# A change to a kernel

A Trainium2 kernel in raw Bass. Each change is traced through the code before it is run; then its result is given, and at the end why.

## The inputs

From the reference program:

~~~python
D_MODEL = 1024
BATCH = 1
SEQ = 256
DEPTH = 1
D_MIX = D_MODEL
ATTN_WIDTH = D_MIX // 2
N_DIFF_HEADS = 4
DIFF_HEAD_DIM = ATTN_WIDTH // (2 * N_DIFF_HEADS)
DIFF_V_DIM = 2 * DIFF_HEAD_DIM
ATTN_QK = N_DIFF_HEADS * 2 * DIFF_HEAD_DIM
POOL_WIDTH = D_MIX - ATTN_WIDTH
POOL_WINDOWS = (2, 4, 8, 16)
N_POOL_GROUPS = len(POOL_WINDOWS)
POOL_GROUP_DIM = POOL_WIDTH // N_POOL_GROUPS
D_IN_PROJ = 2 * ATTN_QK + ATTN_WIDTH + POOL_WIDTH
ROPE_THETA = 500000.0
ROPE_DIM = DIFF_HEAD_DIM // 4
Q_BLOCK = 128
N_EXPERTS = 32
TOP_K = 4
D_EXPERT = D_MODEL
SWIGLU_LIMIT = 7.0
SWIGLU_ALPHA = 1.702
MOE_BLOCK = 128
PLE_DIM = 256
EPS = 1e-6
N_Q_HEADS = 8
N_KV_HEADS = 2
GROUP = N_Q_HEADS // N_KV_HEADS
HEAD_DIM = 64
ROT_DIM = HEAD_DIM // 4
WINDOW = 128
ATTN_BLOCK = 128
ATTN_WIDTH_2 = N_Q_HEADS * HEAD_DIM
KV_WIDTH = N_KV_HEADS * HEAD_DIM
HGRN_HEADS = 4
HGRN_KEY_DIM = 128
HGRN_VAL_DIM = 128
HGRN_KEY_WIDTH = HGRN_HEADS * HGRN_KEY_DIM
HGRN_WIDTH = HGRN_HEADS * HGRN_VAL_DIM
def setup_inputs(seed=0):
    out = dict(first_inputs(seed))
    for name, value in second_inputs(seed + 1).items():
        if name != "x":
            out[name + "_2"] = value
    return out
def setup_inputs(seed=0):
    import zlib
    import numpy as np
    out = dict(_drawn_inputs(seed))
    spreads = {}
    factors = {'lam_k2': 5.372,
     'b_gate': 3.732,
     'b_up': 8.0,
     'b_down': 6.212,
     'ple_gate_norm': 6.747,
     'ple_post_norm': 5.24,
     'norm1_w_2': 4.134,
     'q_norm_w_2': 8.0,
     'k_norm_w_2': 7.299,
     'attn_sinks_2': 200.0,
     'hgrn_lower_bounds_2': 2.836,
     'hgrn_norm_w_2': 20.326,
     'b_router_group_2': 64.0,
     'b_router_expert_2': 64.0,
     'norm2_w_2': 8.0,
     'w_router_group_2': 3.638,
     'w_router_expert_2': 3.527,
     'w_gate_experts_2': 3.305,
     'w_up_experts_2': 3.115,
     'w_down_experts_2': 3.111}
    for name, (base, spread) in spreads.items():
        noise = np.random.default_rng([zlib.crc32(name.encode()), seed]).standard_normal(out[name].shape)
        drawn = base * np.exp(spread * noise) if base else spread * noise
        out[name] = __import__('jax').numpy.asarray(drawn.astype(out[name].dtype))
    for name, factor in factors.items():
        out[name] = (out[name] * factor).astype(out[name].dtype)
    return out
~~~

## The kernel

This version passes the check below. Parts that the changes do not touch are left out, as marked.

~~~python
import math
from contextlib import ExitStack
import numpy as np
import concourse.bass as bass
from concourse import mybir
from concourse.bass import ds
F32 = mybir.dt.float32
I32 = mybir.dt.int32
BF16 = mybir.dt.bfloat16
ALU = mybir.AluOpType
ACT = mybir.ActivationFunctionType
X = mybir.AxisListType.X
P = 128
T = 256
TT = T // P
D = 1024
# ... lines 17 to 19 left out
E = 32
# ... lines 21 to 24 left out
SLOTS = 6
SLOT = 4096
ROPE_THETA = 500000.0
ROT = 16
LEVELS = 7
LAMBDA_INIT = 0.8 - 0.6 * math.exp(-0.3 * 0)
# ... lines 31 to 37 stand in the diff
    sems = {}
    def sem(name):
        if name not in sems:
            sems[name] = ctx.enter_context(nc.semaphore(name))
        return sems[name]
    def sb(name, shape, dt=F32):
        return ctx.enter_context(nc.sbuf_tensor(name, shape, dt))
    with ctx:
        ring = sb("ring", [P, SLOTS, SLOT])
        h = sb("h", [P, TT, D])
        both_x = sb("both_x", [P, 2 * TT * D])
        xs = both_x[:, 0:TT * D].rearrange("p (a n) -> p a n", a=TT)
        xT = both_x[:, TT * D:2 * TT * D].rearrange("p (c t) -> p c t", t=T)
        Z = sb("Z", [P, TT, 4864])
        scr = sb("scr", [P, 9216])
        ps = ctx.enter_context(nc.psum_tensor("ps", [P, 8, 512], F32))
        ident = sb("ident", [P, P])
        zeros = sb("zeros", [P, P])
        ones = sb("ones", [P, P])
        mask_own = sb("mask_own", [P, 2 * P])
        mask_win = sb("mask_win", [P, 2 * P])
        tri = sb("tri", [P, P])
        pair = sb("pair", [P, LEVELS - 1, P // 2])
        iota = sb("iota", [P, CAP])
        sel = sb("sel", [P, E + 1])
        pcol = sb("pcol", [P, 1])
        thr = sb("thr", [P, sum(ROUNDS) - 2])
        gcol = sb("gcol", [P, 5, DC])
        gchunk = sb("gchunk", [P, 4, DC])
        sel2 = sb("sel2", [P, 36])
        freq = sb("freq", [P, ROT // 2])
        posi = sb("posi", [P, 2 * TT], I32)
        posf = sb("posf", [P, 2 * TT])
        ang = sb("ang", [P, 4, 8])
        red = sb("red", [P, 2, 4, 8])
        trig = sb("trig", [P, 2, 4, 8])
        qkw = sb("qkw", [P, 2, 64])
        qkw2 = sb("qkw2", [P, 2, 64])
        lams = sb("lams", [P, 4, 64])
        subln = sb("subln", [P, P])
        brt = sb("brt", [P, E])
        brt2 = sb("brt2", [P, 36])
        sinks = sb("sinks", [P, 8])
# ... lines 81 to 86 stand in the diff
            return ps[:, k, :]
        ss, ms, rt, rstd = (st[:, 2 * k:2 * k + 2] for k in range(4))
        qss, qms, qrt, qrs = (st[:, 8 + 32 * k:40 + 32 * k] for k in range(4))
        lam = st[:, 136:144]
        qkT = scr[:, 0:2048].rearrange("p (g t) -> p g t", t=T)
        sq = scr[:, 0:2048].rearrange("p (a n) -> p a n", a=TT)
# ... lines 93 to 105 left out
        moe = Z[:, 1, :]
        wrt = moe[:, 0:256].rearrange("p (c e) -> p c e", c=DC)
        wrt2 = Z[:, 0, 4096:4608].rearrange("p (c e) -> p c e", c=DC)
        act_g2, act_t2, act_h2 = (Z[:, 0, 4096 + P * k:4096 + P * (k + 1)] for k in range(3))
        xT_flat = xT[:, :, :].rearrange("p c t -> p (c t)")
        parts = (xT_flat[:, 1536:1792], Z[:, 0, 4608:4864])
        STRIPS = (4, 2)
        hT = xs[:, :, :].rearrange("p a n -> p (a n)").rearrange("p (c t) -> p c t", t=T)
# ... lines 114 to 117 left out
        logit = moe[:, 288:360].rearrange("p (a e) -> p a e", a=TT)
        msk, gat, eqs, pre = (moe[:, 360 + 64 * k:424 + 64 * k].rearrange("p (a e) -> p a e", a=TT) for k in range(4))
        rank = moe[:, 616:1128].rearrange("p (a r) -> p a r", a=TT)
        top = moe[:, 1128:1144].rearrange("p (a k) -> p a k", a=TT)
        few = moe[:, 1144:1256]
        one_hot = moe[:, 1256:1384].rearrange("p (a s) -> p a s", a=TT)
        gated = moe[:, 1384:1640].rearrange("p (a n) -> p a n", a=TT)
        back = moe[:, 1640:1896]
        picked = moe[:, 1896:2408]
        hid = moe[:, 2408:2920]
# ... lines 128 to 137 stand in the diff
        X_DVE = {name: n + 1 for n, name in enumerate(("one_hot", "picked", "min", "clip", "prod", "hidden", "gated"))}
        X_ACT = {name: n + 1 for n, name in enumerate(("rows", "sigmoid", "hid", "y"))}
        def cols(name, lo, n):
            src = w[name][0].rearrange("(p c) n -> p c n", p=P)
            return src[:, :, lo:lo + n], src.shape[1], n
# ... lines 143 to 146 left out
        homes = [ring[:, s, :] for s in range(SLOTS)] + [scr[:, 0:SLOT], scr[:, SLOT:2 * SLOT], Z[:, 0, 0:SLOT], both_x[:, :]]
        def slot(s, c, n):
            return homes[s][:, 0:c * n].rearrange("p (c n) -> p c n", c=c)
# ... lines 150 to 153 left out
                  (chunks(W2, 0, 512), 6), (chunks(W2, 512, 256), 8), (chunks(W2, 768, 512), 10),
                  (chunks(W2, 1280, 512), 12), (chunks(W2, 1792, 512), 14), (chunks(W2, 2304, 512), 16),
                  (chunks(W2, 2816, 512), 18), (chunks(W2, 3328, 512), 20), (chunks(W2, 3840, 512), 22),
                  (chunks(W2, 4352, 512), 24), ((w["w_branch_attn_2"][0].rearrange("(k i d) n -> k d i n", k=2, i=4), 4, 1024), 28),
                  (cols("w_branch_hgrn_2", 0, 1024), 32), (cols("w_out_2", 0, 512), 34), (cols("w_out_2", 512, 512), 36)]
# ... lines 159 to 166 stand in the diff
        UPS = ("w_up", "w_up_experts_2")
# ... lines 168 to 187 stand in the diff
                pieces = []
                for name in (GATES[0], UPS[0]):
                    v = src(name, "a (p c) n -> p (a c n)")
                    pieces += [v[:, 0:SLOT], v[:, SLOT:2 * SLOT]]
                v = src(DOWNS[0], "a (j p c) n -> p j (a c n)", j=2)
                pieces += [v[:, 0, :], v[:, 1, :]]
# ... lines 194 to 200 stand in the diff
        AHEAD = ("one_hot", "picked", "rows", "gathered", "turned")
        STEPS = {"act": ["rows", "sigmoid", "back", "hid", "y"], "pe": ["gathered", "turned", "back", "hid", "scattered"]}
        def count(k, q, who, step, p):
            if q[0] == "m":
                before = 0 if k == 0 else E + 1 if step in AHEAD else E
# ... lines 206 to 213 left out
        def stage(eng, k, q, n, name):
            used = sem(f"used{k + 1}" if q[0] == "m" else f"over_used{k}")
            eng.wait_ge(used, n * PER[k] + (LAST[k][name] + 1))
        def middle_full(i):
            s = i % SLOTS
            return full[s], 16 * (1 + IN_FIRST + i // SLOTS + 1)
        p_tok = xT_flat[:, 0:512].rearrange("p (a n) -> p a n", a=TT)
        pT = xT_flat[:, 512:1024].rearrange("p (c t) -> p c t", t=T)
        w_p = xs[:, :, :]
# ... lines 223 to 231 left out
        q_e, k_e = xs[:, 0, :], xs[:, 1, :]
# ... lines 233 to 239 left out
        totals, at = [fg], 0
        for level in range(LEVELS - 1):
            n = T * 4 >> (level + 1)
            totals.append(hq[:, at:at + n])
            at += n
        full = [sem(f"slot_full{s}") for s in range(SLOTS + 4)]
        block = ctx.enter_context(nc.Block())
        @block.sync
        def _(sp):
# ... lines 249 to 251 left out
            for s, (src, c, n) in enumerate(front):
                per = c // FRONT_PIECES[s]
                for part in range(FRONT_PIECES[s]):
                    r = slice(part * per, (part + 1) * per)
                    sp.dma_start(slot(s, c, n)[:, r, :], src[:, r, :]).then_inc(sem("first_half") if s == part == 0 else full[s], 16)
# ... lines 257 to 263 left out
            for k, name in enumerate(("ffn_norm", "norm2_w_2", "ple_gate_norm", "norm1_w_2")):
                late(gchunk[:, k, :], w[name][0].rearrange("(c p) -> p c", p=P))
            for k, name in enumerate(("q_norm_w_2", "k_norm_w_2")):
# ... lines 267 to 275 left out
            def fill_first():
                for i, home, src in expert_loads(0, E - 1, 0):
                    if home < 4:
                        sp.wait_ge(sem("proj"), 2 * home + 2)
                    else:
                        sp.wait_ge(sem("mix_ready"), 4)
                    sp.dma_start(homes[home], src).then_inc(full[home], 16)
                for i, home, src in expert_loads(0, E - 2, 1):
                    if i < 2:
                        sp.wait_ge(sem("out1"), 2 * home - 6)
                    else:
# ... lines 287 to 302 stand in the diff
                        if home < SLOTS:
                            sp.wait_ge(sem("dense2"), last_use[home])
                        else:
# ... lines 306 to 312 stand in the diff
                            sp.wait_ge(sem("used2"), freed_by(i))
                        if at == E - 1 and i > 0:
                            half = SLOT // 2
                            sp.dma_start(homes[home][:, 0:half], src[:, 0:half]).then_inc(sem(f"last_half{i}"), 16)
                            sp.dma_start(homes[home][:, half:SLOT], src[:, half:SLOT]).then_inc(full[home], 16)
                        else:
                            sp.dma_start(homes[home], src).then_inc(full[home], 16)
                for e in range(3, 7):
                    fill_expert(e, e, lambda i: 3 * e + i - (9 if 3 * e + i < 19 else 8))
                with sp.Fori(1, (E - 5) // TRIPLE) as n:
                    for u in range(TRIPLE):
                        fill_expert(n * TRIPLE + (4 + u), 7 + u, lambda i: n * 9 + (3 * (4 + u) + i - 8))
                fill_expert(E - 1, E - 1, lambda i: 3 * (E - 1) + i - 8)
            def fill_leftover(k):
                sp.wait_ge(sem("list"), k + 1)
                n = sp.value_load(lst[0:1, 0:1], min_val=0, max_val=NLIST)
                with sp.If(n > 0):
                    with sp.Fori(0, n) as i:
                        e = sp.value_load(lst[0:1, ds(i + 1, 1)], min_val=0, max_val=E - 1)
                        sp.wait_ge(sem(f"over_used{k}"), i * PER[k])
                        sp.wait_ge(sem(f"used{k + 1}"), PER[k] * E)
                        for i_piece, home, src in expert_loads(k, e, 0):
                            sp.dma_start(homes[home], src).then_inc(sem(f"over_full{k}_{i_piece}"), 16)
                    sp.wait_ge(sem(f"over_used{k}"), n * PER[k])
# ... lines 337 to 343 stand in the diff
                    sp.wait_ge(sem("used1"), last_in_first[s] + 1)
                else:
                    sp.wait_ge(sem("dense2"), middle[i - SLOTS][1])
                if i == ATTN_PIECE:
                    sp.dma_start(slot(s, c, n)[0:64], src[0]).then_inc(sem("attn_half"), 16)
                    sp.dma_start(slot(s, c, n)[64:P], src[1]).then_inc(full[s], 16)
                    continue
                sp.dma_start(slot(s, c, n), src).then_inc(full[s], 16)
            last_use = [max(x[1] for x in middle[s::SLOTS]) for s in range(SLOTS)]
# ... lines 353 to 360 left out
        def _(pool):
# ... lines 362 to 391 left out
            for g, win in enumerate((2, 4, 8, 16)):
# ... lines 393 to 412 left out
            for part in range(3):
                for i, name in enumerate(("b_gate", "b_up")):
# ... lines 415 to 445 left out
        def _(act):
            def load(dst, src, name="small_loaded"):
                act.dma_start(dst, src, allow_slow_non_contiguous=src.shape[-1] * src.ap[-1][0] != src.shape[-1]).then_inc(sem(name), 16)
            def norm(k, ready):
                for a in range(TT):
                    ready(a)
                    dump = {A_NORM: xs[:, a, :], F_NORM: f_squares[a], N2_NORM: n2_squares[a]}.get(k, squares_out[:, a, :])
# ... lines 453 to 457 left out
            for k, name in enumerate(("positions", "positions_2")):
# ... lines 459 to 463 left out
            for k, name in enumerate(("q_norm", "k_norm")):
                small(qkw[:, k, :], w[name][0].partition_broadcast(P))
            for k, name in enumerate(("lam_q1", "lam_k1", "lam_q2", "lam_k2")):
# ... lines 467 to 521 left out
            def experts(k, ready):
# ... lines 523 to 537 left out
                def sigmoid(q, p, n):
# ... lines 539 to 541 left out
                    else:
                        stage(act, k, q, n, "gate_up")
# ... lines 544 to 551 left out
                def leave_y(q, p, n):
                    stage(act, k, q, n, "down")
                    act.copy(y[:, 0:(512, 256)[k]], bank((7, 5)[k])[:, 0:(512, 256)[k]]).then_inc(done_by(q, "act", "y"), 1)
                def leave_rows(q, p):
                    after(act, k, q, "pe", "gathered", p)
                    act.copy(rows[k], bank(6)[:, 0:(512, 256)[k]]).then_inc(done_by(q, "act", "rows"), 1)
                q = f"m{k}_"
                leave_rows(q, 0)
                if k == 0:
                    def chained(p):
                        sigmoid(q, p, p)
                        leave_back(q, p)
                        leave_rows(q, p + 1)
                        leave_hid(q, p)
                        leave_y(q, p, p)
                    with act.Fori(0, EMB_AT) as p:
                        chained(p)
                    act.wait_ge(sem("p_turned"), 1)
                    act.copy(pT, bank(5).rearrange("p (c t) -> p c t", c=2)).then_inc(sem("p_copied"), 1)
                    for a in range(TT):
                        act.wait_ge(sem("emb_copied"), a + 1)
                        act.activation((Z[:, 0, 3072:4096], xs[:, 1, :])[a], emb[a], ACT.Square,
                                       accum_out=qss[:, a:a + 1]).then_inc(sem("emb_sumsq"), 1)
                    act.wait_ge(sem("mean_sq"), EMB_NTH)
                    act.activation(qrt[:, 0:2], qms[:, 0:2], ACT.Sqrt).then_inc(sem("root"), 1)
                    with act.Fori(EMB_AT, EXTRA_AT) as p:
                        chained(p)
                    p = EXTRA_AT
                    act.wait_ge(sem("x_pe"), X_PE["gathered"])
                    act.copy(rows[0][:, 0:256], bank(6)[:, 0:256]).then_inc(sem("x_act"), 1)
# ... lines 582 to 584 left out
                    act.activation(x_t, x_g, ACT.Sigmoid, scale=1.702).then_inc(sem("x_act"), 1)
                    leave_hid(q, p)
                    act.wait_ge(sem("x_pe"), X_PE["hid"])
                    act.copy(x_hid, bank(6)[:, 0:256]).then_inc(sem("x_act"), 1)
                    act.wait_ge(sem("x_pe"), X_PE["down"])
                    act.copy(y[:, 0:512], bank(7)).then_inc(done_by(q, "act", "y"), 1)
                    leave_rows(q, p + 1)
                    act.wait_ge(sem("used1"), 6 * p + 6)
                    act.copy(x_back, bank(5)[:, 256:512])
                    for t in range(4):
                        r, c = 64 * (t // 2), 256 * (t % 2)
                        last = act.copy(x_y[r:r + 32, c:c + 256], bank(5)[32 * t:32 * (t + 1), 0:256])
                    last.then_inc(sem("x_act"), 1)
                    with act.Fori(EXTRA_AT + 1, E) as p:
                        chained(p)
                else:
                    with act.Fori(0, E - 1) as p:
# ... lines 602 to 613 left out
                with act.If(n > 0):
                    with act.Fori(0, n) as p:
# ... lines 616 to 629 left out
            def leave_gate(b):
                a, n = b // 2, b % 2
                act.wait_ge(sem("dense2"), b + 1)
                act.activation(xs[:, a, 512 * n:512 * (n + 1)], bank(b), ACT.Sigmoid, scale=rstd[:, a:a + 1]).then_inc(sem("ple_gate"), 1)
# ... lines 634 to 660 left out
            act.activation(xs[:, 0, :], hq, ACT.Sigmoid).then_inc(sem("q_sig"), 1)
# ... lines 662 to 668 left out
            for a, sc in enumerate((sA0, sA1)):
# ... lines 670 to 690 left out
        def _(dve):
# ... lines 692 to 697 left out
            def norm(k):
# ... lines 699 to 702 left out
                for a in range(TT):
                    ts(xs[:, a, :], h[:, a, :], rstd[:, a:a + 1], None, ALU.mult).then_inc(sem("norm_xs"), 1)
# ... lines 705 to 716 left out
            def rope(view, which, ngroup):
# ... lines 718 to 723 left out
                for k, (x, y) in enumerate(((t1, cos), (t2, sin), (t2, cos), (t1, sin))):
# ... lines 725 to 745 left out
            for f, shift in enumerate((0.0, 0.25)):
# ... lines 747 to 802 left out
            for a in range(TT):
                dve.wait_ge(sem("pool_y"), a + 1)
                tt(xs[:, a, 512:1024], bank(4 + a), pscale, ALU.mult).then_inc(sem("mix_ready"), 1)
# ... lines 806 to 820 left out
            for a in range(TT):
                tt(xs[:, a, 0:512].rearrange("p (g d) -> p g d", d=P), o[:, 4 * a:4 * a + 4, :],
# ... lines 823 to 839 left out
            def experts(k):
# ... lines 841 to 953 left out
                fits, start, before, first, below = (few[0:E, c:c + 1] for c in (18, 24 if k == 0 else 18, 25, 26, 27))
# ... lines 955 to 969 left out
                if k == 0:
                    step(dve.tensor_copy(few[0:E, 24:26], bank(7)[0:E, 400:402]))
                    dve.wait_ge(sem("listing_dve"), 1)
                    step(stt(out=first, in0=before, scalar=0.0, in1=fits, op0=ALU.is_equal, op1=ALU.mult))
                    step(ts(below, before, 1.0, None, ALU.min))
                    step(tt(start, start, below, ALU.subtract))
                    step(tt(extra, extra, first, ALU.subtract))
# ... lines 977 to 987 left out
                if k == 0:
                    chosen, found = row[:, 33:34], row[:, 34:35]
                    own, gap, place, rank_of = (row[:, c:c + 1] for c in (35, 36, 37, 38))
                    by_place, moved = order_row[:, 0, 0:E + 1], order_row[:, 1, 0:E + 1]
                    step(ts(own, found, -float(E - 1 - EXTRA_AT), float(E - 1 - EXTRA_AT), ALU.mult, ALU.add))
                    step(tt(own, own, chosen, ALU.add))
                    ts(rank_of, own, float(E - NO_RANK), found, ALU.add, ALU.mult)
                    step(ts(gap, own, -1.0, float(E - 1 - EXTRA_AT), ALU.mult, ALU.add))
                    step(ts(place, own, -float(E - 1), None, ALU.add))
                    step(ts(by_place, iota[0:1, 0:E + 1], float(E - 1), -1.0, ALU.min, ALU.mult))
                    step(ts(moved, by_place, place, gap, ALU.is_equal, ALU.mult))
                    step(stt(out=moved, in0=moved, scalar=float(E - 1), in1=by_place, op0=ALU.add, op1=ALU.add))
                    step(dve.tensor_copy(moved[:, EXTRA_AT:EXTRA_AT + 1], own))
# ... lines 1001 to 1009 left out
                if k == 0:
                    dve.wait_ge(sem("list"), 1)
                    def at(p):
                        return dve.value_load(lst[0:1, ds(p + ORDER, 1)], min_val=0, max_val=E - 1)
                    def chained(p):
                        own_e, next_e = at(p), at(p + 1)
                        gate(q, p, own_e, own_e)
                        choose(q, next_e)
                        activate(q, p, p)
                        choose_bias(q, next_e)
                        leave(q, p)
                        gather(q, p + 1)
                    def chained_with_extra(p):
                        def x_done(ins):
                            ins.then_inc(sem("x_dve"), 1)
                        own_e, next_e = at(p), at(p + 1)
# ... lines 1026 to 1033 left out
                        x_done(tt(x_picked.rearrange("p (c j s) -> p c j s", **by_chunk),
# ... lines 1035 to 1039 left out
                        dve.wait_ge(sem("used1"), 6 * p + 4)
                        x_done(ts(x_g, bank(6)[:, 0:256], 7.0, None, ALU.min))
                        x_done(ts(x_h, bank(6)[:, 256:512], 7.0, -7.0, ALU.min, ALU.max))
                        leave(q, p)
                        dve.wait_ge(sem("x_dve"), X_DVE["clip"])
                        x_done(stt(out=x_h, in0=x_h, scalar=1.0, in1=x_g, op0=ALU.add, op1=ALU.mult))
                        dve.wait_ge(sem("x_dve"), X_DVE["prod"])
                        dve.wait_ge(sem("x_act"), X_ACT["sigmoid"])
                        x_done(tt(x_h, x_h, x_t, ALU.mult))
# ... lines 1049 to 1057 left out
                    with dve.Fori(0, EMB_AT) as p:
                        chained(p)
# ... lines 1060 to 1062 left out
                    dve.wait_ge(sem("emb_sumsq"), 2)
# ... lines 1064 to 1069 left out
                    with dve.Fori(EMB_AT, EXTRA_AT) as p:
                        chained(p)
                    chained_with_extra(EXTRA_AT)
                    with dve.Fori(EXTRA_AT + 1, E) as p:
                        chained(p)
                    after(dve, k, q, "dve", "picked", E)
                else:
                    def chained(p, ahead=True):
                        gate(q, p, p, p)
                        if ahead:
                            choose(q, p + 1)
                        activate(q, p, p)
                        if ahead:
                            gather(q, p + 1)
                    with dve.Fori(0, E - 1) as p:
                        chained(p)
                    chained(E - 1, False)
# ... lines 1087 to 1089 left out
                with dve.If(n > 0):
                    with dve.Fori(0, n) as p:
# ... lines 1092 to 1129 left out
            def embed(b):
                dve.wait_ge(sem("ple_gate"), b + 1)
                e = emb[b // 2][:, 512 * (b % 2):512 * (b % 2 + 1)]
                step(tt(e, e, half(xs, b), ALU.mult))
# ... lines 1134 to 1183 left out
            step(tt(hq, hq, xs[:, 0, :], ALU.mult))
# ... lines 1185 to 1199 left out
            for a, sc in enumerate((sA0, sA1)):
# ... lines 1201 to 1210 left out
            def level(k):
# ... lines 1212 to 1214 left out
                whole = totals[k].rearrange("p (b two) -> p b two", two=2)
                n = whole.shape[1]
                if k < LEVELS - 1:
                    dve.tensor_tensor(totals[k + 1], whole[:, :, 0], whole[:, :, 1], ALU.mult).then_inc(sem("total"), 1)
                for v, other in ((q_e, 0), (k_e, 1)):
                    v = split(v, size)[:, :, 1 - other, :]
                    tt(v, v, whole[:, :, other, None].broadcast_to([P, n, size]), ALU.mult).then_inc(sem("level"), 1)
# ... lines 1222 to 1250 left out
            for a, sc in enumerate((sA0, sA1)):
# ... lines 1252 to 1277 left out
            for b in range(4):
# ... lines 1279 to 1281 left out
                tt(xs[:, a, r], bank(b), Z[:, a, 1792 + 512 * n:2304 + 512 * n], ALU.mult).then_inc(sem("branch_a"), 1)
# ... lines 1283 to 1286 left out
            for b in range(4):
# ... lines 1288 to 1292 left out
                tt(xs[:, a, r], xs[:, a, r], t, ALU.add).then_inc(sem("mixed"), 1)
# ... lines 1294 to 1299 left out
        def _(pe):
# ... lines 1301 to 1308 left out
            def project_in(j):
                u, a = j // 2, j % 2
                pe.wait_ge(sem("norm_xT"), 2 * a + 2)
                pe.wait_ge(*((full[u], 16) if j else (sem("first_half"), 16)))
                if j >= 2:
                    pe.wait_ge(sem("z_copied"), j - 1)
                for c in range(DC):
                    if j == 0 and c == DC // 2:
                        pe.wait_ge(full[0], 16)
                    last = pe.matmul(bank(j % 2), xT[:, c, a * P:(a + 1) * P], slot(u, DC, 512)[:, c, :],
# ... lines 1319 to 1374 left out
            def out_half(b, half):
                n, a = b // 2, b % 2
                pe.wait_ge(full[4 + n], 16)
                for c in range(4 * half, 4 * half + 4):
                    last = pe.matmul(bank((4, 5, 0, 1)[b]), xT[:, c, a * P:(a + 1) * P], slot(4 + n, DC, 512)[:, c, :],
# ... lines 1380 to 1383 left out
            for a in range(TT):
                turn_chunks(bank(2 + a), xs[:, a, 512:1024])
# ... lines 1386 to 1402 left out
            for a in range(TT):
                turn_chunks(bank(6 + a), xs[:, a, 0:512])
# ... lines 1405 to 1418 left out
            def experts(k):
# ... lines 1420 to 1465 left out
                def turn_rows(q, p):
                    after(pe, k, q, "act", "rows", p)
                    n = (4, 2)[k]
                    for c in range(n):
                        last = pe.transpose(bank(6)[:, c * P:(c + 1) * P], rows[k][:, c:n * P:n], ident[:, :])
# ... lines 1471 to 1483 left out
                def gate_up_slot(s, where, filled):
                    filled(s)
                    v = slot(where(s), 4, 1024)
# ... lines 1487 to 1490 left out
                def gate_up(q, p, where, filled, freed, second_half=None, between=None):
                    if k == 0:
                        gate_up_bias(q, p)
                        for s in range(4):
                            if s == 2 and between:
                                between()
                            gate_up_slot(s, where, filled).then_inc(freed, 1)
                        return
                    after(pe, k, q, "dve", "picked", p)
                    for s in range(2):
                        if s == 1 and between:
                            between()
                        filled(s)
                        v = slot(where(s), DC, 512)
                        for c in range(DC):
                            if c == DC // 2 and second_half:
                                second_half(s)
                            chunk = 4 * (c % 2) + c // 2
                            for t in range(4):
                                last = pe.matmul(bank(4)[CAP2 * t:CAP2 * (t + 1), P * s:P * (s + 1)],
                                                 picked[:, chunk * CAP2:(chunk + 1) * CAP2], v[:, c, t:512:4],
                                                 start=c == 0, stop=True, skip_group_check=True)
                        last.then_inc(freed, 1)
# ... lines 1514 to 1526 left out
                def down(q, p, where, filled, freed, second_half=None):
                    after(pe, k, q, "act", "hid", p)
                    if k == 1:
                        filled(2)
                        v = slot(where(2), 4, 1024)
                        for j in range(4):
                            if j == 2 and second_half:
                                second_half(2)
                            for t in range(4):
                                last = pe.matmul(bank(5)[CAP2 * t:CAP2 * (t + 1), 0:T], hid[:, CAP2 * j:CAP2 * (j + 1)],
                                                 v[:, j, T * t:T * (t + 1)], start=j == 0, stop=True, skip_group_check=True)
                        last.then_inc(freed, 1)
                        return
                    after(pe, k, q, "dve", "hid", p)
                    for g in range(2):
                        down_slot(g, where, filled).then_inc(freed, 1)
                def down_slot(g, where, filled):
                    filled(4 + g)
                    v = slot(where(4 + g), 4, 1024)
# ... lines 1546 to 1560 left out
                            r = slice(CAP2 * t, CAP2 * (t + 1))
                            last = pe.matmul(bank(t)[:, 256 * a:256 * (a + 1)], back[r, a * P:(a + 1) * P],
                                             y[r, 0:T], start=False, stop=True, skip_group_check=True)
                    last.then_inc(done_by(q, "pe", "scattered"), 1)
                def rest(q, p, where, filled, freed):
                    after(pe, k, q, "act", "back", p)
# ... lines 1567 to 1586 stand in the diff
                pe.wait_ge(sem("listing_dve"), 2 * k + 1)
                if k == 0:
                    pe.wait_ge(sem("gates_copied"), 1)
                width = (2, 1)[k]
                pe.matmul(bank(7)[0:E, 400:400 + width], tri[0:E, 0:E], few[0:E, 17:17 + width], start=True, stop=True)\
                    .then_inc(sem("listing_pe"), 1)
# ... lines 1593 to 1595 left out
                def list_rounds():
                    pe.wait_ge(sem("listing_dve"), 2 * k + 2)
                    row = bank(7)[0:1, 410:445]
                    if k == 0:
                        first = few[0:E, 26:27]
                        pe.matmul(row[:, 33:34], first, pcol[0:E, :], start=True, stop=True)
                        pe.matmul(row[:, 34:35], first, ones[0:E, 0:1], start=True, stop=True)
                    pe.matmul(row[:, 0:1], ones[0:E, 0:1], few[0:E, 17:18], start=True, stop=True)
                    pe.matmul(row[:, 1:17], pcol[0:E, :], few[0:E, 32:48], start=True, stop=True)
# ... lines 1605 to 1612 stand in the diff
                        gather_rows(q, p + 1)
# ... lines 1614 to 1622 stand in the diff
                            for t in range(4):
                                last = pe.matmul(bank(6)[32 * t:32 * (t + 1), out:out + 256], x_picked[:, 32 * chunk:32 * (chunk + 1)],
                                                 v[:, c, t:1024:4], start=False, stop=True, skip_group_check=True)
                        return last
                    def x_bias(i):
                        for t in range(4):
# ... lines 1629 to 1635 stand in the diff
                                last = pe.matmul(bank(6)[32 * j:32 * (j + 1), 0:256].rearrange("p (q c) -> p q c", c=2),
                                                 one_hot[:, a, 0:32], h[:, a, :].rearrange("p (q c) -> p q c", c=DC)[:, :, 2 * j:2 * (j + 1)],
                                                 start=a == 0, stop=a == TT - 1, skip_group_check=True)
                        last.then_inc(sem("x_pe"), 1)
                        gate_up_bias(q, p)
                        gate_up_slot(0, where, filled)
                        pe.wait_ge(sem("x_act"), X_ACT["rows"])
                        for c in range(2):
                            last = pe.transpose(bank(6)[:, c * P:(c + 1) * P], rows[0][:, c:256:2], ident[:, :])
                        last.then_inc(sem("x_pe"), 1)
                        gate_up_slot(1, where, filled).then_inc(sem("x_pe"), 1)
                        pe.wait_ge(sem("x_dve"), X_DVE["picked"])
                        x_bias(0)
                        x_gate_up(0).then_inc(freed, 1)
                        x_gate_up(1).then_inc(freed, 1)
                        gate_up_slot(2, where, filled)
                        x_bias(1)
                        x_gate_up(2).then_inc(freed, 1)
                        gate_up_slot(3, where, filled).then_inc(sem("x_pe"), 1)
                        x_gate_up(3).then_inc(freed, 1)
# ... lines 1656 to 1661 left out
                        down_slot(0, where, filled)
                        pe.wait_ge(sem("x_dve"), X_DVE["hidden"])
                        for j in range(2):
                            last = pe.transpose(bank(6)[:, j * P:(j + 1) * P], x_h[:, j * P:(j + 1) * P], ident[:, :])
                        last.then_inc(sem("x_pe"), 1)
                        down_slot(1, where, filled).then_inc(sem("x_pe"), 1)
# ... lines 1668 to 1673 left out
                        for g in range(2):
                            v = slot(where(4 + g), 4, 1024)
                            for c in range(4):
                                for t in range(4):
                                    last = pe.matmul(bank(5)[32 * t:32 * (t + 1), 0:256], x_hid[:, g * P + 32 * c:g * P + 32 * (c + 1)],
                                                     v[:, c, 256 * t:256 * (t + 1)], start=g == 0 and c == 0, stop=True, skip_group_check=True)
                            last.then_inc(freed, 1)
                            if g == 0:
# ... lines 1682 to 1688 stand in the diff
                                          start=False, stop=True, skip_group_check=True)
                        back_turn(q, p + 1)
                        gather_rows(q, p + 2)
# ... lines 1692 to 1711 stand in the diff
                            last = pe.transpose(bank(5)[:, c * T + a * P:c * T + (a + 1) * P], p_tok[:, a, c:256:2], ident[:, :])
                    last.then_inc(sem("p_turned"), 1)
                    pe.wait_ge(sem("p_copied"), 1)
                    for a in range(TT):
                        if a == 1:
                            pe.wait_ge(sem("emb_copied"), 1)
                        for n in range(2):
                            for c in range(2):
                                last = pe.matmul(bank(4 + n), pT[:, c, a * P:(a + 1) * P], w_p[:, c, 512 * n:512 * (n + 1)],
# ... lines 1721 to 1737 stand in the diff
                        gather_rows(q, p + 1)
# ... lines 1739 to 1751 stand in the diff
                        else:
                            pe.wait_ge(sem(f"last_half{i}"), 16)
                    def second_half(i):
                        if i > 0:
                            whole(i)
                    scatter(q, E - 2)
                    back_turn(q, E - 1)
                    gate_up(q, E - 1, where, first_half, freed, second_half)
                    after(pe, k, q, "act", "back", E - 1)
                    hid_turn(q, E - 1)
                    down(q, E - 1, where, first_half, freed, second_half)
# ... lines 1763 to 1766 left out
                with pe.If(n > 0):
                    with pe.Fori(0, n) as p:
                        def filled(s):
                            pe.wait_ge(sem(f"over_full{k}_{s}"), 16 * (p + 1))
                        freed = sem(f"over_used{k}")
                        def where(i):
                            return place(k, 0, i)
                        gather_rows(q, p)
                        turn_rows(q, p)
                        gate_up(q, p, where, filled, freed)
                        back_turn(q, p)
                        rest(q, p, where, filled, freed)
# ... lines 1779 to 1791 left out
            def ple_gate(b):
# ... lines 1793 to 1795 left out
                v = slot(n, DC, 512)
# ... lines 1797 to 1812 left out
            def project(i, between=None):
# ... lines 1814 to 1820 left out
                v = slot(m % SLOTS, DC, n)
# ... lines 1822 to 1826 left out
                else:
                    for c in range(DC):
                        if c == DC // 2 and between:
                            between()
# ... lines 1831 to 1880 left out
            def products(k):
# ... lines 1882 to 1884 left out
                rows = P if k < LEVELS - 1 else size
                for n in range(4):
                    for a in range(TT):
                        g = n * TT + a
                        last = pe.matmul(bank(2 + k % 2)[0:rows, g * 64:(g + 1) * 64].rearrange("p (b j) -> p b j", j=size),
                                         tokens(k_e, n, a)[:, 0:rows], split(tokens(q_e, n, a), size)[:, :, 1, :],
# ... lines 1891 to 1953 left out
            v_a, v_h = slot(12 % SLOTS, 4, 1024), slot(13 % SLOTS, 4, 1024)
# ... lines 1955 to 1969 left out
            for b in range(4):
                pe.wait_ge(sem("mixed"), 2 * (b // 2) + 2)
                turn(bank(b), xs[:, b // 2, :], 4 * (b % 2), DC, 4, "mix_turned")
            pe.wait_ge(sem("mix_copied_act"), 5)
            pe.wait_ge(sem("mix_copied_dve"), 3)
            for b in range(4):
                n, a = b // 2, b % 2
                pe.wait_ge(*middle_full(14 + n))
                v = slot(2 + n, DC, 512)
# ... lines 1979 to 2003 left out
~~~

## The check

Each version is built for the chip and then run in the instruction-level simulator with its race detector on. The run must end, and the outputs must be finite and agree with the reference within bounds. A version can fail by a data race, a semaphore race, a deadlock, NaN or inf, wrong values, a read of memory that it has not written, or a refusal by the build. The simulator fills memory that was never written with NaN and refuses most reads of bytes that still belong to an earlier tile.

## Change 1, to the kernel above

~~~diff
--- before.py
+++ after.py
@@ -31,7 +31,7 @@
 A_NORM, F_NORM, G_NORM, N1_NORM, N2_NORM = range(5)
 NORM_NTH = (1, 5, 7, 8, 11)
 QK_NTH, SUB_NTH, EMB_NTH, QK2_NTH, HG_NTH = (2, 3), 4, 6, 9, 10
-BIAS_AT, EMB_AT, EXTRA_AT = 9, 13, 18
+EMB_AT, NINE_AT, EXTRA_AT = 5, 8, 18
 Q, K, U, V = range(4)
 def two_blocks(nc, w, out):
     ctx = ExitStack()
@@ -81,6 +81,7 @@
         lbc = sb("lbc", [P, 2, 4])
         lb = sb("lb", [P, 3, 4])
         hnorm = sb("hnorm", [P, P])
+        rows0 = sb("rows0", [P, 512])
         st = sb("st", [P, 160])
         lst = sb("lst", [1, 80], I32)
         def bank(k):
@@ -128,10 +129,10 @@
         y = moe[:, 2920:3432]
         pick_bias = moe[:, 3432:3432 + CAP // 2].bitcast(BF16)
         gates_T = moe[0:E, 3496:3496 + T]
-        rows = (xT_flat[:, 1024:1536], moe[:, 3432:3688])
-        spare = xs[:, :, :].rearrange("p a n -> p (a n)")
-        x_picked, x_hid, x_g, x_t, x_h, x_back = (spare[:, 256 * k:256 * (k + 1)] for k in range(6))
-        x_y = spare[:, 1536:2048]
+        rows = (rows0[:, :], moe[:, 3432:3688])
+        spare = Z[:, 0, 2048:3072]
+        x_picked, x_hid, x_g, x_t = (spare[:, 256 * k:256 * (k + 1)] for k in range(4))
+        x_h, x_back, x_y = Z[:, 0, 4608:4864], moe[:, 3496:3752], spare[:, 512:1024]
         order_row = xT_flat[0:1, 1792:2016].rearrange("p (k n) -> p k n", n=56)
         ORDER, RANK_OF_EXTRA, NO_RANK = 34, 68, ROUNDS[0] * E
         X_PE = {name: n + 1 for n, name in enumerate(("gathered", "turned", "gate", "up", "hid", "down", "back"))}
@@ -159,8 +160,9 @@
         ATTN_PIECE = 12
         in_slot = [len(range(s, len(middle), SLOTS)) for s in range(SLOTS)]
         FRONT_PIECES = [2] + [1] * (SLOTS - 1)
-        IN_FIRST = E * 6 // 8
-        FULL0 = ([1] * SLOTS + [0] * 2, [1 + IN_FIRST + n for n in in_slot] + [IN_FIRST] * 2 + [0] * 2)
+        IN_FIRST = NINE_AT * 6 // 8 + (E - NINE_AT) * 6 // 9
+        FULL0 = ([1] * SLOTS + [0] * 4,
+                 [1 + IN_FIRST + n for n in in_slot] + [IN_FIRST] * 2 + [0, (E - NINE_AT) * 6 // 9])
         FF = (1024, 512)
         HC = (4, 2)
         GATES = ("w_gate", "w_gate_experts_2")
@@ -168,20 +170,24 @@
         DOWNS = ("w_down", "w_down_experts_2")
         PER = (6, 3)
         HOME = ((0, 1, 2, 3, 6, 7, 4, 5), (4, 5, 0, 1, 6, 7, 8, 2, 3))
-        QUAD, TRIPLE = 4, 3
-        ROUND = (QUAD, TRIPLE)
+        TRIPLE = 3
         TOPK = (4, 2)
         NR = (32, 36)
-        def place(k, u, i):
-            return HOME[k][(PER[k] * u + i) % len(HOME[k])]
-        def earlier_uses(k, u, i):
-            return (PER[k] * u + i) // len(HOME[k])
         ONCE = 9
+        def first_place(n):
+            if n < 6 * NINE_AT:
+                return HOME[0][n % 8], n // 8
+            m = n - 6 * NINE_AT
+            if m % 9 == 0:
+                return ONCE, m // 9
+            return HOME[0][m % 9 - 1], 6 * NINE_AT // 8 + m // 9
         def second_place(n):
             if n <= ONCE:
                 return (HOME[1][n] if n < ONCE else ONCE), 0
             return HOME[1][(n - 1) % 9], (n - 1) // 9
-        def expert_loads(k, e, u, place=place):
+        def place(k, p, i):
+            return (first_place, second_place)[k](PER[k] * p + i)[0]
+        def expert_loads(k, e, p):
             def src(name, text, **sizes):
                 return w[name][0, ds(e, 1)].rearrange(text, p=P, **sizes)
             if k == 0:
@@ -194,7 +200,7 @@
             else:
                 pieces = [src(GATES[1], "a (p c) n -> p (a c n)"), src(UPS[1], "a (p c) n -> p (a c n)"),
                           src(DOWNS[1], "a (p j) n -> p (a j n)")]
-            return [(i, place(k, u, i), piece) for i, piece in enumerate(pieces)]
+            return [(i, place(k, p, i), piece) for i, piece in enumerate(pieces)]
         LAST = ({"gate": 1, "up": 3, "down": 5}, {"gate_up": 1, "down": 2})
         NEXT = (["one_hot", "one_hot", "bias", "picked"], ["one_hot", "one_hot", "picked"])
         OWN = (["gated", "gated", "gate_min", "clip", "prod", "hidden", "hid"], ["gated", "gated", "prod", "hidden"])
@@ -287,16 +293,19 @@
                         sp.wait_ge(sem("used1"), i - 1)
                     sp.dma_start(homes[home], src).then_inc(full[home], 16)
                 sp.wait_ge(sem("list"), 1)
-                def fill_listed(p, u):
+                def fill_listed(p, at):
                     e = sp.value_load(lst[0:1, ds(p + ORDER, 1)], min_val=0, max_val=E - 1)
-                    for i, home, src in expert_loads(0, e, u):
-                        sp.wait_ge(sem("used1"), p * 6 + (i - 7))
+                    for i, home, src in expert_loads(0, e, at):
+                        if p is at and home == ONCE:
+                            sp.wait_ge(sem("emb_sumsq"), 2)
+                        else:
+                            sp.wait_ge(sem("used1"), p * 6 + (i - (7 if at < NINE_AT else 8)))
                         sp.dma_start(homes[home], src).then_inc(full[home], 16)
-                for p in (2, 3):
+                for p in range(2, NINE_AT + TRIPLE):
                     fill_listed(p, p)
-                with sp.Fori(1, E // QUAD) as n:
-                    for u in range(QUAD):
-                        fill_listed(n * QUAD + u, u)
+                with sp.Fori(1, (E - NINE_AT) // TRIPLE) as n:
+                    for at in range(NINE_AT, NINE_AT + TRIPLE):
+                        fill_listed(n * TRIPLE + at, at)
             def fill_second():
                 for u in range(TRIPLE):
                     for i, home, src in expert_loads(1, u, u):
@@ -306,7 +315,7 @@
                             sp.wait_ge(sem("mixed"), 4)
                         sp.dma_start(homes[home], src).then_inc(full[home], 16)
                 def fill_expert(e, at, freed_by):
-                    for i, home, src in expert_loads(1, e, at, lambda k, at, i: second_place(3 * at + i)[0]):
+                    for i, home, src in expert_loads(1, e, at):
                         if home == ONCE:
                             sp.wait_ge(sem("partial"), 2)
                         else:
@@ -337,7 +346,7 @@
                     sp.sem_inc(sem("over_left"), 1)
             fill_first()
             fill_leftover(0)
-            last_in_first = {HOME[0][i % 8]: i for i in range(6 * E - 8, 6 * E)}
+            last_in_first = {first_place(i)[0]: i for i in range(6 * E - 9, 6 * E)}
             for i, ((src, c, n), _) in enumerate(middle):
                 s = i % SLOTS
                 if i < SLOTS:
@@ -1567,20 +1576,11 @@
                     hid_turn(q, p)
                     down(q, p, where, filled, freed)
                     scatter(q, p)
-                def main(n, u):
-                    def where(i):
-                        return place(0, u, i)
+                def weights(p, n=0):
                     def filled(i):
-                        home, per_round = where(i), PER[0] * QUAD // len(HOME[0])
-                        pe.wait_ge(full[home], n * (16 * per_round) + 16 * (earlier_uses(0, u, i) + 1 + FULL0[0][home]))
-                    return where, filled, sem("used1")
-                def main2(e, n=0):
-                    def where(i):
-                        return second_place(3 * e + i)[0]
-                    def filled(i):
-                        home, earlier = second_place(3 * e + i)
-                        pe.wait_ge(full[home], n * 16 + 16 * (earlier + 1 + FULL0[1][home]))
-                    return where, filled, sem("used2")
+                        home, earlier = (first_place, second_place)[k](PER[k] * p + i)
+                        pe.wait_ge(full[home], n * (16 * PER[k] * TRIPLE // 9) + 16 * (earlier + 1 + FULL0[k][home]))
+                    return lambda i: place(k, p, i), filled, sem(f"used{k + 1}")
                 q = f"m{k}_"
                 fill((2, 1)[k])
                 gather_rows(q, 0)
@@ -1605,8 +1605,8 @@
                     pe.matmul(row[:, 17:33], few[0:E, (24, 18)[k]:(25, 19)[k]], few[0:E, 32:48], start=True, stop=True)\
                         .then_inc(sem("listing_pe"), 1)
                 if k == 0:
-                    def chained(p, n, u, prev):
-                        gate_up(q, p, *main(n, u), between=None if prev is not None else list_rounds)
+                    def chained(p, prev, *pieces):
+                        gate_up(q, p, *pieces, between=None if prev is not None else list_rounds)
                         if prev is not None:
                             scatter(q, prev)
                         back_turn(q, p)
@@ -1614,9 +1614,9 @@
                         after(pe, k, q, "act", "back", p)
                         hid_turn(q, p)
                         turn_rows(q, p + 1)
-                        down(q, p, *main(n, u))
+                        down(q, p, *pieces)
                     def x_gate_up(s):
-                        v, out = slot(place(0, EXTRA_AT % QUAD, s), 4, 1024), 256 * (s // 2)
+                        v, out = slot(place(0, EXTRA_AT, s), 4, 1024), 256 * (s // 2)
                         for c in range(4):
                             cc = 4 * (s % 2) + c
                             chunk = 4 * (cc % 2) + cc // 2
@@ -1629,7 +1629,7 @@
                             pe.matmul(bank(6)[32 * t:32 * (t + 1), 256 * i:256 * (i + 1)], pick_bias[:, 0:32],
                                       bias_gu[:, D * i + t:D * (i + 1):4], start=True, stop=True, skip_group_check=True)
                     def chained_with_extra(p):
-                        where, filled, freed = main(p // QUAD, p % QUAD)
+                        where, filled, freed = weights(p)
                         pe.wait_ge(sem("x_dve"), X_DVE["one_hot"])
                         for a in range(TT):
                             for j in range(4):
@@ -1682,7 +1682,7 @@
                                 turn_rows(q, p + 1)
                         scatter(q, p)
                         pe.wait_ge(sem("x_act"), X_ACT["y"])
-                        gate_up(q, p + 1, *main((p + 1) // QUAD, (p + 1) % QUAD))
+                        gate_up(q, p + 1, *weights(p + 1))
                         for a in range(TT):
                             for j in range(2):
                                 pe.matmul(bank(2 * a + j), x_back[64 * j:64 * j + 32, a * P:(a + 1) * P], x_y[64 * j:64 * j + 32, :],
@@ -1692,20 +1692,13 @@
                         after(pe, k, q, "act", "back", p + 1)
                         hid_turn(q, p + 1)
                         turn_rows(q, p + 2)
-                        down(q, p + 1, *main((p + 1) // QUAD, (p + 1) % QUAD))
-                    def four(n):
-                        for u in range(1, QUAD):
-                            chained(n * QUAD + u, n, u, n * QUAD + (u - 1))
-                        chained(n * QUAD + QUAD, n + 1, 0, n * QUAD + (QUAD - 1))
-                    chained(0, 0, 0, None)
-                    with pe.Fori(0, (BIAS_AT - 1) // QUAD) as n:
-                        four(n)
+                        down(q, p + 1, *weights(p + 1))
+                    for p in range(EMB_AT):
+                        chained(p, p - 1 if p else None, *weights(p))
                     for a in range(TT):
                         for j in range(2):
                             pe.matmul(bank(2 * a + j), gates_T[:, a * P:(a + 1) * P], bias_dn[:, 512 * j:512 * (j + 1)],
                                       start=False, stop=True, skip_group_check=True)
-                    with pe.Fori((BIAS_AT - 1) // QUAD, (EMB_AT - 1) // QUAD) as n:
-                        four(n)
                     pe.wait_ge(sem("p_loaded"), 32)
                     for c in range(2):
                         for a in range(TT):
@@ -1721,17 +1714,20 @@
                                                  start=c == 0, stop=c == 1)
                         last.then_inc(sem("emb_dense"), 1)
                     pe.wait_ge(sem("emb_copied"), 2)
-                    with pe.Fori((EMB_AT - 1) // QUAD, (EXTRA_AT - 2) // QUAD) as n:
-                        four(n)
-                    chained(EXTRA_AT - 1, (EXTRA_AT - 1) // QUAD, (EXTRA_AT - 1) % QUAD, EXTRA_AT - 2)
+                    def rounds(first, last):
+                        with pe.Fori(0, (last - first) // TRIPLE) as n:
+                            for p in range(first, first + TRIPLE):
+                                chained(n * TRIPLE + p, n * TRIPLE + (p - 1), *weights(p, n))
+                    for p in range(EMB_AT, NINE_AT):
+                        chained(p, p - 1, *weights(p))
+                    rounds(NINE_AT, EXTRA_AT - 1)
+                    chained(EXTRA_AT - 1, EXTRA_AT - 2, *weights(EXTRA_AT - 1))
                     chained_with_extra(EXTRA_AT)
-                    with pe.Fori((EXTRA_AT + 2) // QUAD, E // QUAD) as n:
-                        for u in range(QUAD):
-                            chained(n * QUAD + u, n, u, n * QUAD + (u - 1))
+                    rounds(EXTRA_AT + 2, E)
                     scatter(q, E - 1)
                 else:
-                    def chained(p, prev, *weights):
-                        gate_up(q, p, *weights, between=None if prev is not None else list_rounds)
+                    def chained(p, prev, *pieces):
+                        gate_up(q, p, *pieces, between=None if prev is not None else list_rounds)
                         if prev is not None:
                             scatter(q, prev)
                         back_turn(q, p)
@@ -1739,13 +1735,13 @@
                         after(pe, k, q, "act", "back", p)
                         hid_turn(q, p)
                         turn_rows(q, p + 1)
-                        down(q, p, *weights)
+                        down(q, p, *pieces)
                     for p in range(4):
-                        chained(p, p - 1 if p else None, *main2(p))
+                        chained(p, p - 1 if p else None, *weights(p))
                     with pe.Fori(0, (E - 5) // TRIPLE) as n:
                         for u in range(4, 4 + TRIPLE):
-                            chained(n * TRIPLE + u, n * TRIPLE + (u - 1), *main2(u, n))
-                    where, whole, freed = main2(E - 1)
+                            chained(n * TRIPLE + u, n * TRIPLE + (u - 1), *weights(u, n))
+                    where, whole, freed = weights(E - 1)
                     def first_half(i):
                         if i == 0:
                             whole(0)
~~~

### Trace

1. The hunks, in order.
 - Constants: `BIAS_AT` goes; `EMB_AT` 13→5; `NINE_AT` = 8 is new.
 - New SBUF buffer `rows0` [P, 512].
 - `rows[0]` moves from `xT_flat[:, 1024:1536]` to `rows0`. The extra round's scratch moves from `xs` to `Z[:, 0, 2048:3072]`, `Z[:, 0, 4608:4864]` and `moe[:, 3496:3752]`.
 - `IN_FIRST` and `FULL0` are recounted, now for homes 0 to 9.
 - `first_place` is added: eight homes to piece 47, then nine, with home 9 (`both_x`) as the ninth. `place` and `expert_loads` now take the position.
 - SP `fill_listed`: waits on `used1`, or on `emb_sumsq` for home 9; loop shape changes.
 - `fill_expert` and `last_in_first` follow the new mapping.
 - PE: `weights` replaces `main` and `main2`; loops go from four positions to three.

2. Space, since `rows0` adds 2048 bytes per partition. Large buffers: `ring` 98304, `h` 8192, `both_x` 16384, `Z` 38912, `scr` 36864, together 198656. `ident`, `zeros`, `ones` 1536, masks 2048, `tri` 512, `pair` 1536: 204288. `picked` holds 512 columns for eight chunks, which suggests CAP = 64, so `iota` is 256: 204544. The remaining small ones, `rows0` included, come to about 7800 with `thr` estimated, and padding to 32 bytes adds under 300. The total is near 212600. The Trainium skill's SBUF page gives about 208 KiB usable, 212992 bytes. It fits narrowly; `CAP` and `ROUNDS` are defined in omitted lines.

3. Does `first_place` map consistently? Home 9 is `both_x`, 4096 columns, so a piece fits. n = 47 gives `HOME[0][7]` = 5 with 5 earlier fills. n = 48 gives m = 0, home 9, 0 earlier. n = 49 gives m = 1, home 0, 6 + 0 earlier; pieces 0, 8, ..., 40 are six, which agrees. n = 191: m = 143, 143 % 9 = 8, home 5, 6 + 15 = 21 earlier. IN_FIRST = 6 + 16 = 22 matches 22 fills of that home. Home 9 gets 144 / 9 = 16, and `FULL0[1][9]` = 16. The counts agree.

4. PE loops. Positions 0 to 4 are unrolled, then the bias matmuls and the embedding, then 5 to 7. `rounds(8, 17)` makes 3 trips for 8 to 16; 17 is unrolled; the extra round covers 18 and 19; `rounds(20, 32)` makes 4 trips for 20 to 31. Per trip 18 pieces pass, two per home, and `16 * 6 * 3 // 9` = 32. Trip n = 1 at p = 8, i = 0: position 11, piece 66, m = 18, home 9, 2 earlier fills, wanted 48; the line gives 32 + 16 = 48. Trip 3 of the last loop, p = 20, i = 0: piece 174, m = 126, 14 earlier, wanted 240; 96 + 16 * 9 = 240. Good. ACT and DVE also divide at `EMB_AT` = 5 and `EXTRA_AT` = 18, so their orders agree with PE.

5. Does the scratch reuse overlap live data? `x_y` is `spare[512:1024]`, the bytes of `x_g` and `x_t`. ACT writes `x_y` after `used1` ≥ 6p + 6. PE reaches that after waiting `X_DVE["hidden"]`, past the product that reads `x_t`. Closed. `x_back` lies on `gates_T`; PE reads `gates_T` before position 5, and ACT's same wait at position 18 is far later. Closed. The homes of `emb` and the biases are in omitted lines.

6. The first load of home 9: position 8, i = 0. `p is at` holds, so it waits `emb_sumsq` ≥ 2. ACT's second square writes `xs[:, 1, :]` and increments that. The squares follow `emb_copied`, which follows the PE matmuls on `pT` and `w_p`. The visible users of `both_x` are done by then.

7. Now the general wait: `p * 6 + (i - 8)` for at ≥ 8. Piece n reuses the home of n - 9, so `used1` must reach n - 8. At n = 49, 41 covers piece 40 in home 0. At n = 56, 48 covers piece 47 in home 5. Both are exact, with no slack.

8. The second load of home 9: piece 57, position 9, i = 3, m = 9. Is it covered by the same wait? `for p in range(2, NINE_AT + TRIPLE): fill_listed(p, p)` passes one integer twice for positions 2 to 10, so `p is at` is true at 9, too. The branch taken is `sp.wait_ge(sem("emb_sumsq"), 2)`, already satisfied at position 8. The wait required is `used1` ≥ 49.

9. Could earlier waits on SP supply 49? Before piece 57, SP waits at position 9 for i = 0, 1, 2: 54 - 8, 54 - 7, 54 - 6, that is 46, 47, 48. The last says pieces 0 to 47 are free. Piece 48 is the previous tenant of home 9, and PE frees it with increment 49, after `gate_up_slot(0)` at position 8. Loading the order entry waits on nothing later. So one increment is missing.

10. What follows at that point? When `used1` reaches 48, from `down` of position 7, SP issues piece 57 into `both_x`. PE then begins position 8 and reads piece 48 from the same bytes through `slot(9, 4, 1024)`. Nothing orders the write with the read. Also SP has not waited for piece 48's completion on `full[9]`, so two DMA writes to `both_x` are unordered; the Trainium skill's DMA page says one queue does not order their completion. The 16 for piece 48 may likewise be mixed with increments of piece 57.

11. In the later loops `p` is a register expression, so `p is at` is false and home 9 waits on `used1`: position 11, i = 0 waits 66 - 8 = 58, exactly past piece 57. Only piece 57 is unguarded. `last_in_first` over the last nine pieces covers all nine homes, and the `fill_expert` mapping equals the old lambda.

12. Weighing: the missing wait is static and occurs on every run, at position 9. The conflicting access to `both_x`, DMA write against PE read and against the previous DMA write, is the main fault. The mixed completion counts on `full[9]` are a secondary face of it, and wrong values would come only after. The forecast is a data race on `both_x`.

Verdict before the run: it fails with a data race (chance of passing: 6 in 100).

### Result

The version failed with a data race.

~~~text
RaceCondition: Single-core race (core 0)
WRITE(both_x) without proper synchronization with prior op READ(both_x) which is PE instruction #841, but this WRITE is only synchronized with PE instructions through #835. The current op is SDMA packets on HWDGE queue of SP (qSPDynamicHW) engines 0,1,2,3,4,5,6,7,8,9,10,11,12,13,14,15 (#82 on engine 0).
Prior Instruction I-3970 :  PE Matmult out=[dt.float32@ps_set+264192:[[4096, 64], [1, 512]]] in=[dt.float32@both_x_set+512:[[4096, 128], [1, 512]], dt.float32@Z_set+6760:[[9728, 128], [1, 64]]] start_tensor_calc=False stop_tensor_calc=True tile_size=(128, 64) tile_position=(0, 64) 
Current Instruction I-357 :  SP DMACopy wait:S[emb_sumsq]>=2 out=[dt.float32@both_x_set:[[4096, 128], [1, 4096]], R64[SP_bcreg0_lo:SP_bcreg0_hi]] in=[dt.float32@in_w_up_set:R[SP_tmp_351][[8192, 128], [1, 4096]], R64[SP_bcreg0_lo:SP_bcreg0_hi]] queue=qSPDynamicHW mode=Copy oob_is_err=True cce_op=AluOpType.bypass single_packet=False ant_dge_precooked=True  update:S[slot_full9]+=16
~~~

## Trying a fix

Steps 8 to 10 found this. The write waiting `S[emb_sumsq]>=2`, a `w_up` piece into `both_x` on `slot_full9`, fits piece 57; PE #841 reads piece 48 there, while #835 is the last PE instruction that the write is synchronized with.

~~~diff
--- before.py
+++ after.py
@@ -297,5 +297,5 @@
                     e = sp.value_load(lst[0:1, ds(p + ORDER, 1)], min_val=0, max_val=E - 1)
                     for i, home, src in expert_loads(0, e, at):
-                        if p is at and home == ONCE:
+                        if p is at and at == NINE_AT and home == ONCE:
                             sp.wait_ge(sem("emb_sumsq"), 2)
                         else:
~~~

Only piece 48 keeps the `emb_sumsq` wait; piece 57 now waits for `used1` at 54 + 3 - 8 = 49, the release of piece 48, which PE gives only after waiting on `full[9]`. That release needs no later load, so no deadlock follows. Counts and space stay unchanged. The remaining risk is a second fault behind this one, over an omitted user of `both_x` or the moved scratch in `Z`. Chance of passing: 80 in 100.

The patched version passed the check.

The run confirms that the one added term removes the race and that nothing hidden behind it fails the check; the patched version was not run on a chip. The patch cures the fault: piece 57 waits for exactly the release of piece 48, and all else of the change stays. It gives up only an overlap that was never safe. That no omitted user of `both_x` or `Z` conflicts was left open by the forecast, and the run settles it for the simulator only.

## Why change 1 failed

A DMA that refills a home must be ordered after the last read of the piece before it. The simulator's message states this rule for a write after a read. Before the change, experts of the first block used eight homes without `both_x`, and every load in `fill_listed` took the same wait, `p * 6 + (i - 7)`, with no branch for a first fill. A chip would likely be harmed too (not run): the Trainium skill's overview calls unsynchronised access to the same memory a real hazard, and weights can be overwritten while PE reads them.

The trace in hindsight. The forecast was right, by the real cause. Steps 8 and 9 decided it, and both hold: one evaluates `p is at` at position 9, the other recounts the earlier SP waits.

Step 2 rested on a guessed `CAP` and an estimate of `thr`; the version built, so space sufficed. Step 5 left the homes of `emb` and the biases open, and step 6 relied on the unseen increment of `emb_copied`; the patched version settles both for the simulator only.

Step 10 also named unordered DMA writes and mixed counts on `full[9]`. The message does not report these. The patched version does not have them: `used1` ≥ 49 comes only after PE has waited for piece 48's load and read it.

To carry over. When a buffer's first fill gets its own wait in a loop that is partly unrolled, enumerate every unrolled trip that takes that branch. The buffer's second fill must wait for the release of the first.
